# A change to a kernel

A Trainium2 kernel in raw Bass for eight cores. Each change is traced through the code before it is run; then its result is given, and at the end why.

## The reference

~~~python
import math
import jax, jax.numpy as jnp
from jax import lax
import numpy as np
D_MODEL = 2048
BATCH = 4
SEQ = 4096
DEPTH = 1
N_DIFF_HEADS = 6
HEAD_DIM = 128
V_HEAD_DIM = 2 * HEAD_DIM
ATTN_QK_WIDTH = N_DIFF_HEADS * 2 * HEAD_DIM
ATTN_V_WIDTH = N_DIFF_HEADS * V_HEAD_DIM
LAYER_INDEX = 1
LAMBDA_INIT = 0.8 - 0.6 * math.exp(-0.3 * (LAYER_INDEX - 1))
Q_BLOCK = 128
ROPE_THETA = 500000.0
ROT_DIM = HEAD_DIM // 4
N_FOURIER_GROUPS = 4
FOURIER_GROUP_DIM = 128
FOURIER_WIDTH = N_FOURIER_GROUPS * FOURIER_GROUP_DIM
Q_END = ATTN_QK_WIDTH
K_END = Q_END + ATTN_QK_WIDTH
V_END = K_END + ATTN_V_WIDTH
F_END = V_END + FOURIER_WIDTH
GA_END = F_END + D_MODEL
GF_END = GA_END + D_MODEL
IN_WIDTH = GF_END
D_FF = ((8 * D_MODEL // 3 + 255) // 256) * 256
RMS_EPS = 1e-5
kernel_name = "gated_diffattn_fnet_hybrid_block"
def rmsnorm(x, g):
    xf = x.astype(jnp.float32)
    y = xf * lax.rsqrt(jnp.mean(xf * xf, axis=-1, keepdims=True) + RMS_EPS)
    return (y * g.astype(jnp.float32)).astype(x.dtype)
def rope_tables(seq_len, dtype):
    pos = jnp.arange(seq_len, dtype=jnp.float32)
    inv_freq = ROPE_THETA ** (-jnp.arange(0, ROT_DIM, 2, dtype=jnp.float32) / ROT_DIM)
    ang = pos[:, None] * inv_freq[None, :]
    cos = jnp.cos(ang)[None, :, None, None, :].astype(dtype)
    sin = jnp.sin(ang)[None, :, None, None, :].astype(dtype)
    return cos, sin
def partial_rope(x, cos, sin):
    xr, xp = x[..., :ROT_DIM], x[..., ROT_DIM:]
    x1, x2 = xr[..., : ROT_DIM // 2], xr[..., ROT_DIM // 2:]
    rot = jnp.concatenate([x1 * cos - x2 * sin, x2 * cos + x1 * sin], axis=-1)
    return jnp.concatenate([rot, xp], axis=-1)
def diff_attention(q, k, v, lam):
    b, s = q.shape[0], q.shape[1]
    n_blk = s // Q_BLOCK
    scale = 1.0 / math.sqrt(HEAD_DIM)
    qb = jnp.moveaxis(q.reshape(b, n_blk, Q_BLOCK, N_DIFF_HEADS, 2, HEAD_DIM), 1, 0)
    def one_block(qblk):
        sc = jnp.einsum('bqhcd,bkhcd->bhcqk', qblk, k).astype(jnp.float32) * scale
        p = jax.nn.softmax(sc, axis=-1)
        a = (p[:, :, 0] - lam * p[:, :, 1]).astype(v.dtype)
        return jnp.einsum('bhqk,bkhe->bqhe', a, v)
    o = lax.map(one_block, qb)
    return jnp.moveaxis(o, 0, 1).reshape(b, s, N_DIFF_HEADS, V_HEAD_DIM)
def fourier_mix(f):
    ff = jnp.fft.fft2(f.astype(jnp.float32), axes=(1, 3), norm="ortho")
    return jnp.real(ff).astype(f.dtype)
def setup_inputs(seed: int = 0) -> dict:
    key = jax.random.key(seed)
    ks = jax.random.split(key, 16)
    f32 = jnp.float32
    def dense(k, fan_in, fan_out):
        return jax.random.normal(k, (fan_in, fan_out), f32) * fan_in ** -0.5
    return {
        "x": jax.random.normal(ks[0], (BATCH, SEQ, D_MODEL), f32),
        "g_mix": 1.0 + 0.02 * jax.random.normal(ks[1], (D_MODEL,), f32),
        "w_in": dense(ks[2], D_MODEL, IN_WIDTH),
        "lambda_q1": 0.1 * jax.random.normal(ks[3], (HEAD_DIM,), f32),
        "lambda_k1": 0.1 * jax.random.normal(ks[4], (HEAD_DIM,), f32),
        "lambda_q2": 0.1 * jax.random.normal(ks[5], (HEAD_DIM,), f32),
        "lambda_k2": 0.1 * jax.random.normal(ks[6], (HEAD_DIM,), f32),
        "g_subln": 1.0 + 0.02 * jax.random.normal(ks[7], (V_HEAD_DIM,), f32),
        "w_attn_branch": dense(ks[8], ATTN_V_WIDTH, D_MODEL),
        "w_four_branch": dense(ks[9], FOURIER_WIDTH, D_MODEL),
        "w_out": dense(ks[10], D_MODEL, D_MODEL),
        "g_ffn": 1.0 + 0.02 * jax.random.normal(ks[11], (D_MODEL,), f32),
        "w_gate": dense(ks[12], D_MODEL, D_FF),
        "w_up": dense(ks[13], D_MODEL, D_FF),
        "w_down": dense(ks[14], D_FF, D_MODEL),
        "g_final": 1.0 + 0.02 * jax.random.normal(ks[15], (D_MODEL,), f32),
    }
def reference(x, g_mix, w_in, lambda_q1, lambda_k1, lambda_q2, lambda_k2, g_subln,
              w_attn_branch, w_four_branch, w_out, g_ffn, w_gate, w_up, w_down, g_final):
    b, s, _ = x.shape
    cos, sin = rope_tables(s, x.dtype)
    lam = (jnp.exp(jnp.sum(lambda_q1.astype(jnp.float32) * lambda_k1.astype(jnp.float32)))
           - jnp.exp(jnp.sum(lambda_q2.astype(jnp.float32) * lambda_k2.astype(jnp.float32)))
           + LAMBDA_INIT)
    for _ in range(DEPTH):
        h = rmsnorm(x, g_mix)
        z = h @ w_in
        q = z[..., :Q_END].reshape(b, s, N_DIFF_HEADS, 2, HEAD_DIM)
        k = z[..., Q_END:K_END].reshape(b, s, N_DIFF_HEADS, 2, HEAD_DIM)
        v = z[..., K_END:V_END].reshape(b, s, N_DIFF_HEADS, V_HEAD_DIM)
        f = z[..., V_END:F_END].reshape(b, s, N_FOURIER_GROUPS, FOURIER_GROUP_DIM)
        gate_a = jax.nn.sigmoid(z[..., F_END:GA_END])
        gate_f = jax.nn.sigmoid(z[..., GA_END:GF_END])
        q = partial_rope(q, cos, sin)
        k = partial_rope(k, cos, sin)
        o = diff_attention(q, k, v, lam)
        o = rmsnorm(o, g_subln) * (1.0 - LAMBDA_INIT)
        branch_a = o.reshape(b, s, ATTN_V_WIDTH) @ w_attn_branch
        fm = fourier_mix(f).reshape(b, s, FOURIER_WIDTH)
        branch_f = fm @ w_four_branch
        merged = gate_a * branch_a + gate_f * branch_f
        x = x + merged @ w_out
        h2 = rmsnorm(x, g_ffn)
        x = x + (jax.nn.silu(h2 @ w_gate) * (h2 @ w_up)) @ w_down
    return rmsnorm(x, g_final)
~~~

## The kernel

This version passes the check below. Parts that the changes do not touch are left out, as marked.

~~~python
import contextlib
import math
import numpy as np
import ml_dtypes
import concourse.bass as bass
import concourse.mybir as mybir
from concourse.bass_utils import run_bass_kernel_spmd
F32 = mybir.dt.float32
BF16 = mybir.dt.bfloat16
AF = mybir.ActivationFunctionType
ALU = mybir.AluOpType
AX = mybir.AxisListType
D = 2048
S_FULL = 4096
T_OWN = 2048
NH = 6
# ... lines 17 to 35 left out
        key = ('dma', op.sem) if op.is_dma else op.eng
# ... lines 37 to 41 left out
class Sched:
# ... lines 43 to 65 left out
    def _add_wait(self, op, d, kind, force=False):
        w = self.waited[op.eng]
        if d.is_dma:
            key = ('dma', d.sem)
# ... lines 70 to 73 left out
            op.waits.append((key, val, None))
        else:
# ... lines 76 to 83 left out
            op.waits.append((key, None, d))
    def _deps(self, op, reads, writes):
# ... lines 86 to 102 left out
        for d, kind in deps:
            if d is op or (kind == 'waw' and op.is_dma and d.is_dma and op.sem == d.sem):
# ... lines 105 to 114 left out
    def op(self, eng, fn, reads=(), writes=()):
        o = self._new(eng, fn, False, None)
        self._deps(o, reads, writes)
        return o
    def dma(self, eng, fn, reads=(), writes=(), sem=None):
        self.dma_cnt[sem] = self.dma_cnt.get(sem, 0) + 1
        o = self._new(eng, fn, True, sem)
        o.dval = self.dma_cnt[sem]
        self._deps(o, reads, writes)
        return o
# ... lines 125 to 140 left out
    def emit(self):
# ... lines 142 to 148 left out
        with contextlib.ExitStack() as st:
# ... lines 150 to 167 left out
            def _(eng):
                run('pe', eng)
            @block.scalar
            def _(eng):
                run('act', eng)
            @block.vector
            def _(eng):
                run('dve', eng)
            @block.gpsimd
            def _(eng):
                run('pool', eng)
            @block.sync
            def _(eng):
                run('sp', eng)
def build_nc(dbg=False, stop_after=None):
    nc = bass.Bass("TRN2", target_bir_lowering=False)
    S = Sched(nc)
    def din(name, shape):
        return nc.dram_tensor(name, shape, F32, kind="ExternalInput").ap()
    def dscr(name, shape, dt):
        kind = "ExternalOutput" if (dbg and name in dbg) else "Internal"
        return nc.dram_tensor(name, shape, dt, kind=kind).ap()
    xT = din("xT", [16, 128, S_FULL])
    w_z = din("w_z", [68, 128, 16, 128])
# ... lines 192 to 197 left out
    sgn = din("sgn", [128, 1])
# ... lines 199 to 202 left out
    rope_c = din("rope_c", [128, S_FULL])
    rope_s = din("rope_s", [128, S_FULL])
    dft_c = nc.dram_tensor("dft_c", [T_OWN, 1024], BF16, kind="ExternalInput").ap()
    dft_s = nc.dram_tensor("dft_s", [T_OWN, 1024], BF16, kind="ExternalInput").ap()
    dft_cd = din("dft_cd", [128, 4, 128])
    out = nc.dram_tensor("out", [16, 128, T_OWN], F32, kind="ExternalOutput").ap()
    q_scr = dscr("q_scr", [12, 128, T_OWN], BF16)
# ... lines 210 to 215 stand in the diff
    yT_scr = dscr("yT_scr", [4, 128, 4, 512], BF16)
    x2_scr = dscr("x2_scr", [16, 4, 128, 512], F32)
    x3_scr = dscr("x3_scr", [16, 2, 128, 512], F32)
# ... lines 219 to 225 stand in the diff
        S.op('pe', lambda e: e.transpose(out=o, in_=i, identity=idn), reads, writes)
    def act(o, i, func, reads, writes, scale=1.0, bias=None, accum=None):
        kw = {}
        if bias is not None:
            kw['bias'] = bias
        if accum is not None:
            kw['accum_out'] = accum
        S.op('act', lambda e: e.activation(out=o, in_=i, func=func, scale=scale, **kw), reads, writes)
    def tt(eng, o, a, b, op, reads, writes):
        S.op(eng, lambda e: e.tensor_tensor(out=o, in0=a, in1=b, op=op), reads, writes)
    def ts(eng, o, a, s1, s2, op0, op1, reads, writes):
        if s2 is None:
            S.op(eng, lambda e: e.tensor_scalar(out=o, in0=a, scalar1=s1, scalar2=None, op0=op0), reads, writes)
        else:
            S.op(eng, lambda e: e.tensor_scalar(out=o, in0=a, scalar1=s1, scalar2=s2, op0=op0, op1=op1), reads, writes)
    def stt(eng, o, a, s, b, op0, op1, reads, writes):
        S.op(eng, lambda e: e.scalar_tensor_tensor(out=o, in0=a, scalar=s, in1=b, op0=op0, op1=op1), reads, writes)
    def cp(eng, o, i, reads, writes):
        if eng == 'act':
            S.op('act', lambda e: e.copy(out=o, in_=i), reads, writes)
        else:
            S.op(eng, lambda e: e.tensor_copy(out=o, in_=i), reads, writes)
    def recip(o, i, reads, writes):
        S.op('dve', lambda e: e.reciprocal(out=o, in_=i), reads, writes)
    def dma(q, o, i, reads, writes, sem):
        S.dma(q, lambda e: e.dma_start(out=o, in_=i), reads, writes, sem)
    def bcast_rows(ap_row, n):
        return bass.AP(ap_row.tensor, ap_row.offset, [[0, 128], [1, n]])
    def load_kblock(q, tile3, src3, k_tot, t0, tn, reads, writes, sem, ksplit=4):
        for k0 in range(0, k_tot, ksplit):
            k1 = min(k_tot, k0 + ksplit)
            dma(q, tile3[:, k0:k1, :], src3[k0:k1, :, t0:t0 + tn].rearrange("k p t -> p k t"), reads, writes, sem)
    def store_kblock(q, dst3, tile3, k_tot, t0, tn, reads, writes, sem, ksplit=4):
        for k0 in range(0, k_tot, ksplit):
            k1 = min(k_tot, k0 + ksplit)
            dma(q, dst3[k0:k1, :, t0:t0 + tn].rearrange("k p t -> p k t"), tile3[:, k0:k1, :], reads, writes, sem)
    def load_blk(q, tile3, scr4, blk, k_tot, reads, writes, sem, ksplit=8):
        for k0 in range(0, k_tot, ksplit):
            k1 = min(k_tot, k0 + ksplit)
            dma(q, tile3[:, k0:k1, :], scr4[blk, :, k0:k1, :], reads, writes, sem)
    def store_blk(q, scr4, tile3, blk, k_tot, reads, writes, sem, ksplit=8):
        for k0 in range(0, k_tot, ksplit):
            k1 = min(k_tot, k0 + ksplit)
            dma(q, scr4[blk, :, k0:k1, :], tile3[:, k0:k1, :], reads, writes, sem)
    def load_w(tile3, w2, r0, k_tot, c0, cn, writes, sem, ksplit=4):
        for k0 in range(0, k_tot, ksplit):
            k1 = min(k_tot, k0 + ksplit)
            dma('pool', tile3[:, k0:k1, :],
                w2[r0 + k0 * 128:r0 + k1 * 128, c0:c0 + cn].rearrange("(k p) n -> p k n", p=128), [], writes, sem)
    es = contextlib.ExitStack()
    def sb(name, shape, dt):
        return es.enter_context(nc.sbuf_tensor(name, shape, dt))
    def ps(name, shape, dt=F32):
        return es.enter_context(nc.psum_tensor(name, shape, dt))
    phase_tiles = []
    def T(name="t"):
        t = S.tile(name)
        phase_tiles.append(t)
        return t
    def Ts(n, name="t"):
        return [T(name) for _ in range(n)]
    def end_phase():
        nonlocal es
        S.barrier(phase_tiles)
# ... lines 290 to 297 left out
    if not stop('A'):
        hopf = [sb(f"b_h{i}", [128, 8, 2, 1024], F32) for i in range(2)]
        hop = [b[:].rearrange("p k a n -> p (k a n)").bitcast(BF16).rearrange("p (k c n) -> p k c n", k=8, c=8) for b in hopf]
        t_hop = [[Ts(8) for _ in range(8)] for _ in range(2)]
# ... lines 302 to 306 left out
        sqb = [sb(f"b_sq{i}", [128, 512], F32) for i in range(3)]; t_sqb = Ts(3)
        rpb = sb("b_rp", [128, 2, 1024], F32); t_rp = T()
        acc = sb("b_a", [128, 1024], F32); ta = Ts(2)
        gm = sb("b_gm", [128, 16], F32); sg = sb("b_sg", [128, 1], F32); onesb = sb("b_on", [128, 128], F32); epb = sb("b_ep", [128, 1], F32); t_c = T()
        pz = [ps(f"b_pz{i}", [128, 512]) for i in range(8)]; t_pz = Ts(8)
        cnt = {'wr': 0, 'wc': 0, 'out': 0, 'tm': 0, 'sq': 0, 'ws': 0, 'pz': 0}
        def rget(key, bufs, tiles):
            j = cnt[key] % len(bufs)
            cnt[key] += 1
            return bufs[j], tiles[j], f"b_{key}{j}"
        dma('sp', gm[:], g_mix, [], [t_c], 'b_g')
# ... lines 318 to 342 stand in the diff
                bw += [(w_f[0], w_f[1]), (w_f[2], w_f[3])]
            else:
                prev = [x for x in plan[:i] if x[0] == 'u']
                if not prev or prev[-1][2] != m:
                    bw += [(w_z[m[0]], w_z[m[1]])]
        bws = {'i': 0, 'u': 0}
        bslot = {}
        def bw_issue(n=1):
            for _ in range(n):
# ... lines 352 to 356 left out
                for q_ in range(2):
                    dst = b[:, 2 * q_:2 * q_ + 2, :, :].rearrange("p a k n -> p (a k n)")
# ... lines 359 to 361 left out
        def bw_next():
            i = bws['u']
            bws['u'] += 1
            return bslot.pop(i)
# ... lines 366 to 368 left out
            return pz[j], t_pz[j]
        def form_gen(P, hold=()):
            Hf, H, th = hopf[P % 2], hop[P % 2], t_hop[P % 2]
            nx = [0]
            def x_issue(upto, rd=()):
                while nx[0] < min(upto, 16):
                    i = nx[0]
# ... lines 376 to 386 stand in the diff
                    if i == 0:
                        act(acc[:, sl], src, AF.Square, tsrc, [ta[j]])
                    else:
                        b, t, _ = rget('sq', sqb, t_sqb)
                        act(b[:], src, AF.Square, tsrc, [t])
                        if prev is not None:
                            tt('dve', *prev)
                        prev = (acc[:, sl], acc[:, sl], b[:], ALU.add, [t, ta[j]], [ta[j]])
                    yield
            tt('dve', *prev)
            yield
            for j in range(2):
                PR, tpr = pzget()
                S.op('pe', lambda e, PR=PR, j=j: e.matmul(PR[:], lhsT=onesb[:], rhs=acc[:, j * 512:(j + 1) * 512], start=True, stop=True), [t_c, ta[j]], [tpr])
                act(acc[:, j * 512:(j + 1) * 512], PR[:], AF.Ln, [tpr, t_c], [ta[j]], scale=1.0 / D, bias=epb[:, 0:1])
                act(acc[:, j * 512:(j + 1) * 512], acc[:, j * 512:(j + 1) * 512], AF.Exp, [ta[j]], [ta[j]], scale=-0.5)
            yield
            ts('dve', acc[:, 512:1024], acc[:, 512:1024], sg[:, 0:1], None, ALU.mult, None, [ta[1], t_c], [ta[1]])
            for k in range(8):
                t_ = th[k]
                for a in range(2):
                    gk = gm[:, k + 8 * a:k + 8 * a + 1]
                    dst = H[:, k, 4 * a:4 * a + 2, :].rearrange("p c n -> p (c n)")
                    stt('dve', dst, Hf[:, k, a, :], gk, acc[:], ALU.mult, ALU.mult, t_[4 * a:4 * a + 4] + [t_c] + ta, t_[4 * a:4 * a + 4])
                yield
# ... lines 412 to 419 stand in the diff
            if what == 1:
                b, t, _ = rget('ws', wsb, t_ws)
                tt('dve', b[:].rearrange("p k n -> p (k n)"), V[:, 0, :], V[:, 3, :], ALU.add, [tw], [t])
                return {1: (b[:], t)}
            b, t, _ = rget('wc', wcb, t_wc)
            o = b[:].rearrange("p q k n -> p q (k n)")
            if what == 5:
                tt('dve', o, V[:, 0:3:2, :], V[:, 1:4:2, :], ALU.add, [tw], [t])
                return {5: (b[:, 0], t), 2: (b[:, 1], t)}
            tt('dve', o, V[:, 1:3, :], V[:, 3::-3, :], ALU.subtract, [tw], [t])
            return {7: (b[:, 0], t), 6: (b[:, 1], t)}
        def rope(src, tsrc, P, j, dst, tdst):
            pc, tpc, _ = rget('tm', tmb, t_tm)
            px, tpx, _ = rget('tm', tmb, t_tm)
            sl = slice(j * 512, (j + 1) * 512)
# ... lines 435 to 438 left out
        def dest(m, P):
            c0 = P * 1024
# ... lines 441 to 452 left out
        bg = {'g': None, 'rate': 0.0, 'acc': 0.0}
        def step(all_=False):
            bg['acc'] += bg['rate']
            while bg['g'] is not None and (all_ or bg['acc'] >= 1.0):
                bg['acc'] -= 1.0
                try:
                    next(bg['g'])
                except StopIteration:
                    bg['g'] = None
                    bg['acc'] = 0.0
# ... lines 463 to 469 stand in the diff
        for i_, _ in enumerate(form_gen(0)):
            if i_ in (16, 24):
                bw_issue(1)
        units = [i for i, x in enumerate(plan) if x[0] == 'u']
        cur = None
        comb = {}
        rp_cur = [None]
# ... lines 477 to 481 left out
        for i, (kd, P, m) in enumerate(plan):
            H = hop[P % 2]
            th = t_hop[P % 2]
            if kd == 'f':
# ... lines 486 to 488 left out
                for tp_ in range(2):
                    O, tO, so = rget('out', outb, t_out)
                    for q in range(2):
                        sl = slice((tp_ * 2 + q) * 128, (tp_ * 2 + q + 1) * 128)
# ... lines 493 to 505 left out
            ops = {3: (cur[0][:, 0], cur[1]), 4: (cur[0][:, 3], cur[1]), **comb}
            hidx = {2: 0, 5: 5, 1: 3, 3: 7, 4: 4, 6: 2, 7: 6}
            nu = [x for x in units if x > i]
            nxt = None
            fresh = False
            if nu:
                fresh = plan[nu[0]][2] != m
# ... lines 513 to 527 stand in the diff
                rope_load(P)
            B1, B2, B3, B4 = [pzget() for _ in range(4)]
            def prod(n, bk, first):
                Wn, twn = ops[n]
                Pb, tp = bk
                c = hidx[n]
                for k in range(8):
                    mm(Pb[:], Wn[:, k, :], H[:, k, c, :], first and k == 0, k == 7, [twn, th[k][c]], [tp], True)
            X, tX, _ = rget('tm', tmb, t_tm)
            Y, tY, _ = rget('tm', tmb, t_tm)
# ... lines 538 to 583 left out
            for O, tO, so, mi in ((O1, tO1, so1, m[0]), (O2, tO2, so2, m[1])):
                _, dst, td = dest(mi, P)
                late.append(lambda O=O, tO=tO, so=so, dst=dst, td=td: store(O, tO, so, dst, td))
            if nu:
                _, Pn, mn = plan[nu[0]]
                if mn[0] < 24 and mn[0] % 12 < 6 and rp_cur[0] != Pn:
                    rope_load(Pn)
            if nu and fresh:
                bw_issue(1)
                if nxt:
                    cur, comb = nxt, ncomb
                else:
                    cur = None
        for f_ in late:
# ... lines 598 to 631 stand in the diff
        S.op('dve', lambda e: e.reduce_sum(out=lam_s[:, 1:2], in_=lam_w[:, 1, :], axis=AX.X), [t_lam], [t_lam])
        act(lam_s[:, 2:4], lam_s[:, 0:2], AF.Exp, [t_lam], [t_lam])
        tt('dve', lam_s[:, 4:5], lam_s[:, 3:4], lam_s[:, 2:3], ALU.subtract, [t_lam], [t_lam])
        ts('dve', lam_s[:, 5:6], lam_s[:, 4:5], -LAMBDA_INIT, None, ALU.add, None, [t_lam], [t_lam])
        ts('dve', gss[:], gsb[:], 1.0 - LAMBDA_INIT, None, ALU.mult, None, [t_gs], [t_gs])
        neg_lam = lam_s[:, 5:6]
        scale = 1.0 / math.sqrt(128.0)
        csteps = [(h, qb) for h in range(NH) for qb in range(4)]
        def rows_of(i):
            r = [(2 * (i // 4), (i % 4) * 16, 0, 16), (2 * (i // 4), 64 + (i % 4) * 16, 16, 16)]
            a = i * 96
            done_ = 0
            while done_ < 96:
                z, o = (a + done_) // 128, (a + done_) % 128
                n = min(128 - o, 96 - done_)
# ... lines 647 to 756 stand in the diff
        tab = [[sb(f"d_t{i}{w}", [128, 16, 512], BF16) for w in range(2)] for i in range(2)]; t_tab = [Ts(2) for _ in range(2)]
        cdb = sb("d_cd", [128, 4, 128], BF16); cdf = sb("d_cdf", [128, 4, 128], F32); t_cd = T()
        xs_ = [sb(f"d_x{i}", [128, 4, 512], BF16) for i in range(2)]; t_xs_ = Ts(2)
        a2 = [sb(f"d_a{i}", [128, 2, 512], F32) for i in range(2)]; t_a2 = [Ts(2) for _ in range(2)]
        yst = [sb(f"d_y{i}", [128, 2, 512], BF16) for i in range(2)]; t_y = Ts(2)
        pab = [ps(f"d_pab{i}", [128, 512]) for i in range(6)]; t_pab = Ts(6)
        py = [ps(f"d_py{i}", [128, 512]) for i in range(2)]; t_py = Ts(2)
        for c0 in range(0, 16, 8):
            dma('sp', fsb[:, c0:c0 + 8, :], f_scr[c0 * 128:(c0 + 8) * 128, :].rearrange("(c p) n -> p c n", p=128), d_f, [t_f], 'd_f')
        dma('sp', cdf[:], dft_cd, [], [t_cd], 'd_cd')
# ... lines 767 to 774 left out
        for rb in range(2):
            for g in range(4):
                X = xs_[gi % 2]; tX = t_xs_[gi % 2]
                for w in range(2):
                    PP = []
                    for hf in range(2):
                        P = pab[bi % 6]; tp = t_pab[bi % 6]; bi += 1
# ... lines 782 to 799 left out
    K1 = 1024
    BASE = 16512
    def at(name, off, shape, dt):
        return nc.alloc_sbuf_tensor_at(name, shape, dt, offset=BASE + off)
    def rt(name, off, size):
        return S.region(name, off, off + size)
    class Ring:
        def __init__(self, name, off, n, shape, dt, step):
            self.name = name; self.n = n; self.off = off; self.step = step
            self.buf = [at(f"{name}{i}", off + i * step, shape, dt) for i in range(n)]
            self.t = [rt(f"{name}{i}", off + i * step, step) for i in range(n)]
            self.i = 0
        def get(self):
            j = self.i % self.n
            self.i += 1
            return self.buf[j], self.t[j], f"{self.name}{j}"
# ... lines 816 to 822 left out
    CST = 212832 - 1024 - 8 * K1
    g_ffn_s = at("k_gffn", CST, [128, 16], F32)
    g_fin_s = at("k_gfin", CST + 64, [128, 16], F32)
    eps_s = at("k_eps", CST + 128, [128, 1], F32)
    ones_f = at("k_ones", CST + 256, [128, 128], F32)
    t_cst = rt("k_cst", CST, 1024)
    Rb = at("k_R", CST + 1024, [128, 4, 512], F32)
    t_R = [rt("k_R", CST + 1024 + i * 2048, 2048) for i in range(4)]
    dma('sp', g_ffn_s[:], g_ffn, [], [t_cst], 'k_cst')
    dma('sp', g_fin_s[:], g_final, [], [t_cst], 'k_cst')
# ... lines 833 to 839 stand in the diff
    for p in range(2):
        for dc in range(16):
            wq.append((w_o[dc], 16))
    for p in range(2):
        for ff in range(44):
            wq.append((w_gu[ff][:, 0:16, :], 16))
            wq.append((w_gu[ff][:, 16:32, :], 16))
        for dc in range(16):
            wq.append((w_dn[dc][:, 0:16, :], 16))
            wq.append((w_dn[dc][:, 16:32, :], 16))
# ... lines 850 to 865 left out
    for _ in range(6):
        w_issue()
    on_all = at("e_on", 0, [128, 4, 12, 512], BF16)
    y_all = at("e_y", 48 * K1, [128, 4, 4, 512], BF16)
    t_on_ = [rt("e_on", i * 12 * K1, 12 * K1) for i in range(4)]
    t_y_ = [rt("e_y", 48 * K1 + i * 4 * K1, 4 * K1) for i in range(4)]
    mT = at("e_m", 64 * K1, [128, 4, 16, 512], BF16)
    t_mT = [[rt("e_m", 64 * K1 + (tb * 16 + k) * K1, K1) for k in range(16)] for tb in range(4)]
    gring = Ring("eg", 128 * K1, 2, [128, 2, 4, 512], BF16, 8 * K1)
    xring = Ring("ex", 144 * K1, 4, [128, 512], F32, 2 * K1)
# ... lines 876 to 883 stand in the diff
        dma('sp', on_all[:, tb, :, :], oT_scr[tb], [d_oT[tb]], [t_on_[tb]], f"e_on{tb}")
        dma('sp', y_all[:, tb, :, :], yT_scr[tb], [d_yT[tb]], [t_y_[tb]], f"e_y{tb}")
    for dc in range(16):
        W, tw = w_next()
        G, tg = g_cur
        if dc + 1 < 16:
            g_cur = load_gates(dc + 1)
        for tb in range(4):
            PA, tpa = bank()
            PF, tpf = bank()
            for k in range(12):
                mm(PA[:], W[:, k, :], on_all[:, tb, k, :], k == 0, k == 11, [tw, t_on_[tb]], [tpa])
            for k in range(4):
                mm(PF[:], W[:, 12 + k, :], y_all[:, tb, k, :], k == 0, k == 3, [tw, t_y_[tb]], [tpf])
            M1, t1, _ = te.get()
            M2, t2, _ = te.get()
            tt('dve', M1[:], PA[:], G[:, 0, tb, :], ALU.mult, [tpa, tg], [t1])
# ... lines 901 to 906 stand in the diff
    def make_R(tb, pb):
        P, tp = pb
        S.op('pe', lambda e: e.matmul(P[:], lhsT=ones_f[:], rhs=Rb[:, tb, :], start=True, stop=True), [t_cst, t_R[tb]], [tp])
    def fin_R(tb, pb):
        P, tp = pb
        act(Rb[:, tb, :], P[:], AF.Ln, [tp, t_cst], [t_R[tb]], scale=1.0 / D, bias=eps_s[:, 0:1])
        act(Rb[:, tb, :], Rb[:, tb, :], AF.Exp, [t_R[tb]], [t_R[tb]], scale=-0.5)
    def ssq_acc(tb, xv, tx, first, ring):
        if first:
            act(Rb[:, tb, :], xv, AF.Square, [tx], [t_R[tb]])
        else:
            q, tq, _ = ring.get()
# ... lines 919 to 932 left out
    def h_form(p, k):
        th = h_state['t']
        tmpb, t_tb, _ = tmp.get()
# ... lines 936 to 939 left out
        for (kk, j, dst, td) in ((k, 0, B11, th[0][k]), (k + 8, 1, B22, th[1][k]), (k, 1, B12, t_tb), (k + 8, 0, B21, t_tb)):
# ... lines 941 to 957 left out
    for i, (p, dc, j) in enumerate(seq):
# ... lines 959 to 963 left out
        X, tx = xl.pop((p, dc, j))
        P, tp = bank()
# ... lines 966 to 971 left out
        if j == 1:
            w_issue()
            if p == 1:
                if dc == 1:
                    for q in range(2):
                        pb = bank()
# ... lines 978 to 985 left out
    for q in range(2, 4):
        pb = bank()
        make_R(q, pb)
        fin_R(q, pb)
    aT = at("g_a", 64 * K1, [128, 44, 1024], BF16)
    x3T = at("h_x3", 0, [128, 16, 1024], F32)
    fin_q = []
    def fin_one(dc, j):
        v, tv, sv = tmp.get()
# ... lines 995 to 1000 left out
    def combine(g, u, lst):
# ... lines 1002 to 1006 left out
        for n in lst:
            x, y, op, rd = spec[n]
            b, t, _ = wcr.get()
# ... lines 1010 to 1012 left out
    for hf in range(2):
# ... lines 1014 to 1018 left out
        for ff in range(44):
# ... lines 1020 to 1023 left out
            def prod(n, bk, first, last):
                Wn, twn = ops[n]
                P, tp = bk
# ... lines 1027 to 1031 left out
            X, tX, _ = gr.get()
            Y, tY, _ = gr.get()
            Z, tZ, _ = tmp.get()
# ... lines 1035 to 1068 left out
        for dc in range(16):
            ws = [w_next() for _ in range(3)]
            x2b = []
            for j in range(2):
                v, tv, sv = tmp.get()
# ... lines 1074 to 1077 left out
            for j in range(2):
                P, tp = bank()
# ... lines 1080 to 1082 left out
                v, tv = x2b[j]
# ... lines 1084 to 1095 left out
        for j in range(2):
            pb = bank()
# ... lines 1098 to 1102 left out
        for dc in range(16):
# ... lines 1104 to 1189 left out
~~~

## The check

Each version is built for the chip and then run in the instruction-level simulator with its race detector on. The run must end, and the outputs must be finite and agree with the reference within bounds. A version can fail by a data race, a semaphore race, a deadlock, NaN or inf, wrong values, a read of memory that it has not written, or a refusal by the build. The simulator fills memory that was never written with NaN and refuses most reads of bytes that still belong to an earlier tile.

## Change 1, to the kernel above

~~~diff
--- before.py
+++ after.py
@@ -210,6 +210,8 @@
     k_scr = dscr("k_scr", [12, 128, S_FULL], BF16)
     vT_scr = dscr("vT_scr", [12, 128, S_FULL], BF16)
     f_scr = dscr("f_scr", [T_OWN, F_W], BF16)
+    hT_scr = dscr("hT_scr", [2, 128, 16, 512], BF16)
+    z_scr = dscr("z_scr", [32, 2, 128, 512], F32)
     ga_scr = dscr("ga_scr", [4, 128, 16, 512], BF16)
     gf_scr = dscr("gf_scr", [4, 128, 16, 512], BF16)
     oT_scr = dscr("oT_scr", [4, 128, 12, 512], BF16)
@@ -219,7 +221,7 @@
     def dtiles(n):
         return S.tiles(n, "dr")
     d_qT = dtiles(2); d_kT = dtiles(4); d_v = dtiles(4); d_f = dtiles(4)
-    d_ga = dtiles(4); d_gf = dtiles(4); d_oT = dtiles(4); d_yT = dtiles(4)
+    d_hT = dtiles(2); d_z = dtiles(2); d_ga = dtiles(4); d_gf = dtiles(4); d_oT = dtiles(4); d_yT = dtiles(4)
     def mm(o, l, r, st, sp, reads, writes, cont=False):
         S.op('pe', lambda e: e.matmul(o, lhsT=l, rhs=r, start=st, stop=sp, skip_group_check=cont), reads, writes)
     def tr(o, i, idn, reads, writes):
@@ -318,25 +320,27 @@
         dma('sp', sg[:], sgn, [], [t_c], 'b_g')
         S.op('dve', lambda e: e.memset(onesb[:], 1.0), [], [t_c])
         S.op('dve', lambda e: e.memset(epb[:], EPS), [], [t_c])
-        NA = 15
         own = list(range(12))
         for i in range(6):
             own += [12 + 2 * i, 13 + 2 * i]
         own_m = [(2 * i, 2 * i + 1) for i in range(34)]
-        oth_m = [(2 * i, 2 * i + 1) for i in range(6, 18)]
-        def schedule(P0, ms, a, b):
-            n = len(ms)
-            seq_ = [('u', P0, m) for m in ms[:a]]
-            seq_.insert(1, ('f', P0, None))
-            a_ = [('u', P0 + 1, m) for m in ms[:a]]
-            a_.insert(1, ('f', P0 + 1, None))
-            seq_ += a_
-            for m in ms[a:n - b]:
-                seq_ += [('u', P0, m), ('u', P0 + 1, m)]
-            seq_ += [('u', P0, m) for m in ms[n - b:]]
-            seq_ += [('u', P0 + 1, m) for m in ms[n - b:]]
-            return seq_
-        plan = schedule(0, own_m, NA, NA) + schedule(2, oth_m, 12, 0)
+        gates_m = own_m[18:]
+        oth_m = [(2 * i, 2 * i + 1) for i in list(range(12, 18)) + list(range(9, 12)) + list(range(6, 9))]
+        sh_m = own_m[12:16]
+        tail_m = own_m[16:18] + own_m[9:12] + own_m[3:6] + own_m[0:3] + own_m[6:9]
+        plan = [('u', 0, m) for m in gates_m]
+        plan.insert(1, ('f', 0, None))
+        for m in sh_m:
+            plan += [('u', 0, m), ('u', 1, m)]
+        plan.append(('f', 1, None))
+        plan += [('u', 0, m) for m in tail_m]
+        plan += [('u', 1, m) for m in tail_m[::-1]]
+        for P_ in (2, 3):
+            plan += [('u', P_, m) for m in oth_m]
+            plan.append(('f', P_, None))
+        first_of = {}
+        for x in plan:
+            first_of.setdefault(x[1], x)
         bw = []
         for i, (kd, P, m) in enumerate(plan):
             if kd == 'f':
@@ -376,11 +380,13 @@
                     k, a = i % 8, i // 8
                     dma('sp', Hf[:, k, a, :], xT[i, :, P * 1024:(P + 1) * 1024], list(rd), th[k][4 * a:4 * a + 4], f'b_x{P % 2}_{i}')
                     nx[0] += 1
-            x_issue(7, hold)
+            la = 7 if P == 0 else 4
+            x_issue(la, hold)
             prev = None
+            pend = []
             for i in range(16):
                 k, a = i % 8, i // 8
-                x_issue(i + 8)
+                x_issue(i + la + 1)
                 for j in range(2):
                     sl = slice(j * 512, (j + 1) * 512)
                     src, tsrc = Hf[:, k, a, sl], th[k][4 * a + 2 * j:4 * a + 2 * j + 2]
@@ -412,8 +418,20 @@
                 Hk = H[:, k, :, :]
                 tt('dve', Hk[:, 3, :], Hk[:, 0, :], Hk[:, 5, :], ALU.add, [t_[0], t_[5]], [t_[3]])
                 tt('dve', Hk[:, 2:7:4, :], Hk[:, 0:6:5, :], Hk[:, 1:5:3, :], ALU.add, [t_[0], t_[1], t_[4], t_[5]], [t_[2], t_[6]])
-                tt('dve', Hk[:, 7:3:-3, :], Hk[:, 1:5:3, :], Hk[:, 5::-5, :], ALU.subtract, [t_[0], t_[1], t_[4], t_[5]], [t_[7], t_[4]])
+                def last(Hk=Hk, t_=t_):
+                    tt('dve', Hk[:, 7:3:-3, :], Hk[:, 1:5:3, :], Hk[:, 5::-5, :], ALU.subtract, [t_[0], t_[1], t_[4], t_[5]], [t_[7], t_[4]])
+                if P == 1:
+                    for a in range(2):
+                        dma('sp', hT_scr[:, :, k + 8 * a, :].rearrange("t p n -> p t n"), Hk[:, 4 * a:4 * a + 2, :], t_[4 * a:4 * a + 2], d_hT, f'b_hs{k % 2}')
+                    pend.append(last)
+                    if len(pend) > 2:
+                        pend.pop(0)()
+                else:
+                    last()
                 yield
+            for f_ in pend:
+                f_()
+            yield
         def combine_b(w, what):
             W, tw = w
             V = W[:].rearrange("p q k n -> p q (k n)")
@@ -463,7 +481,7 @@
         def start_form(P, n, hold=()):
             step(True)
             bg['g'] = form_gen(P, hold)
-            bg['rate'] = 51.0 / (4 * n - 3)
+            bg['rate'] = 52.0 / (4 * n - 3)
             bg['acc'] = 1.0
             step()
         bw_issue(1)
@@ -513,15 +531,14 @@
                 if fresh and not any(plan[q][0] == 'f' for q in range(i, nu[0])):
                     nxt = bw_next()
             ncomb = {}
-            if P % 2 == 1 and m == (own_m if P == 1 else oth_m)[0]:
+            if (kd, P, m) == first_of[P]:
                 step(True)
-            if i == units[0]:
-                start_form(1, NA - 1, (t_hop[0][7][4],))
-            elif P == 1 and m == own_m[-NA]:
-                start_form(2, NA)
-            elif P == 2 and m == oth_m[0]:
-                step(True)
-                start_form(3, 12)
+                if P == 0:
+                    start_form(1, 15, (t_hop[0][7][4],))
+                elif P == 2:
+                    start_form(3, 12)
+            if P == 1 and m == tail_m[-1]:
+                start_form(2, 13)
             kinds = (dest(m[0], P)[0], dest(m[1], P)[0])
             is_rope = kinds[0] in ('q', 'k') and (m[0] % 12) < 6
             if is_rope and rp_cur[0] != P:
@@ -598,34 +615,41 @@
             f_()
         end_phase()
     if not stop('A') and not stop('B'):
-        kT = [sb(f"c_k{i}", [128, 2, S_FULL], BF16) for i in range(2)]; t_k = Ts(2)
-        vh = [sb(f"c_v{i}", [128, 32, 256], BF16) for i in range(2)]; t_v = Ts(2)
+        kT = [sb(f"c_k{i}", [128, 2, S_FULL], BF16) for i in range(2)]; t_k = [Ts(2) for _ in range(2)]
+        vb = sb("c_v", [128, 32, 256], BF16); t_v = Ts(4)
         qh = [sb(f"c_q{i}", [128, 2, 512], BF16) for i in range(2)]; t_q = Ts(2)
+        p1b = [sb(f"c_p1{i}", [128, S_FULL], BF16) for i in range(3)]; t_p1 = [Ts(2) for _ in range(3)]
+        p2b = [sb(f"c_p2{i}", [128, S_FULL], BF16) for i in range(2)]; t_p2 = [Ts(2) for _ in range(2)]
+        aT = [sb(f"c_a{i}", [128, 32, 512], BF16) for i in range(2)]; t_aT = [[Ts(4) for _ in range(2)] for _ in range(2)]
+        hg = sb("c_h", [128, 16, 512], BF16); t_hg = T()
+        wg = [sb(f"c_w{i}", [128, 16, 128], BF16) for i in range(3)]; t_wg = Ts(3)
+        zo = [sb(f"c_z{i}", [128, 512], F32) for i in range(3)]; t_zo = Ts(3)
+        lac = [sb(f"c_l{i}", [128, 2, 4], F32) for i in range(2)]; t_lac = Ts(2)
+        rl = [sb(f"c_r{i}", [128, 4], F32) for i in range(2)]; t_rl = Ts(2)
         ones = sb("c_ones", [128, 128], BF16); t_ones = T()
-        pT4 = sb("c_p4", [128, 8, 512], BF16); t_p = Ts(8)
-        gs2 = [sb(f"c_gs2{i}", [128, 2, 512], BF16) for i in range(2)]; t_gs2 = Ts(2)
-        gs1 = [sb(f"c_gs1{i}", [128, 512], BF16) for i in range(2)]; t_gs1 = Ts(2)
         lam_in = sb("c_lam", [128, 4, 128], F32); t_lam = T()
         lam_w = sb("c_lamw", [128, 2, 128], F32)
         lam_s = sb("c_lams", [128, 8], F32)
         gsb = sb("c_gs", [128, 2], F32); gss = sb("c_gss", [128, 2], F32); t_gs = T()
         epsb = sb("c_eps", [128, 1], F32)
-        rr = sb("c_rr", [128, 512], F32); t_rr = T()
-        oa = sb("c_oa", [128, 2, 512], F32); t_oa = T()
-        ob = sb("c_ob", [128, 2, 512], F32); t_ob = T()
         oo = sb("c_oo", [128, 2, 512], F32); t_oo = T()
         sq = sb("c_sq", [128, 2, 512], BF16); t_sq = T()
         rstd = sb("c_rstd", [128, 512], F32); t_rstd = T()
-        ssb = sb("c_ssb", [128, 512], F32); t_ssb = T()
+        sgc = sb("c_sg", [128, 1], F32)
         on = [sb(f"c_on{i}", [128, 2, 512], BF16) for i in range(2)]; t_on = Ts(2)
-        psc = [ps(f"c_sc{i}", [128, 512]) for i in range(3)]; t_sc = Ts(3)
-        pacc = [[ps(f"c_acc{s}{j}", [128, 512]) for j in range(2)] for s in range(2)]
-        t_acc = [Ts(2) for _ in range(2)]
-        psm = ps("c_psm", [128, 512]); t_psm = T()
+        psc = [ps(f"c_sc{i}", [128, 1024]) for i in range(2)]; t_sc = Ts(2)
+        pacc = [ps(f"c_acc{j}", [128, 512]) for j in range(2)]; t_acc = Ts(2)
+        pg = [ps(f"c_pg{j}", [128, 512]) for j in range(2)]; t_pg = Ts(2)
+        pgi = [0]
+        def pgget():
+            j = pgi[0] % 2
+            pgi[0] += 1
+            return pg[j], t_pg[j]
         S.op('dve', lambda e: e.memset(ones[:], 1.0), [], [t_ones])
         S.op('dve', lambda e: e.memset(epsb[:], EPS), [], [t_gs])
         dma('sp', lam_in[:].rearrange("p a b -> p (a b)"), bass.AP(lams.tensor, 0, [[0, 128], [1, 512]]), [], [t_lam], 'c_lam')
         dma('sp', gsb[:], g_sub, [], [t_gs], 'c_gs')
+        dma('sp', sgc[:], sgn, [], [t_gs], 'c_gs')
         tt('dve', lam_w[:, 0, :], lam_in[:, 0, :], lam_in[:, 1, :], ALU.mult, [t_lam], [t_lam])
         tt('dve', lam_w[:, 1, :], lam_in[:, 2, :], lam_in[:, 3, :], ALU.mult, [t_lam], [t_lam])
         S.op('dve', lambda e: e.reduce_sum(out=lam_s[:, 0:1], in_=lam_w[:, 0, :], axis=AX.X), [t_lam], [t_lam])
@@ -647,110 +671,154 @@
                 r.append((2 * z + 1 if z < 3 else 6 + z - 3, o, 32 + done_, n))
                 done_ += n
             return r
-        def c_load_kv(h):
+        def c_load_k(h):
             b = h % 2
             for c in range(2):
                 for (m, o, p0, n) in rows_of(2 * h + c):
-                    dma('sp', kT[b][p0:p0 + n, c, :], k_scr[m, o:o + n, :], d_kT, [t_k[b]], f'c_k{b}')
-            for c0 in range(0, 32, 8):
-                S.dma('sp', lambda e, c0=c0: e.dma_start_transpose(out=vh[b][:, c0:c0 + 8, :], in_=vT_scr[2 * h:2 * h + 2, :, c0 * 128:(c0 + 8) * 128].rearrange("a p n -> (a p) n")),
-                      d_v, [t_v[b]], f'c_v{b}')
+                    dma('sp', kT[b][p0:p0 + n, c, :], k_scr[m, o:o + n, :], d_kT, [t_k[b][c]], f'b_x1_{4 + 2 * b + c}')
+        def c_load_v(h, j):
+            S.dma('sp', lambda e: e.dma_start_transpose(out=vb[:, 8 * j:8 * j + 8, :], in_=vT_scr[2 * h:2 * h + 2, :, j * 1024:(j + 1) * 1024].rearrange("a p n -> (a p) n")),
+                  d_v, [t_v[j]], f'b_x1_{j}')
         def c_load_q(si):
             h, qb = csteps[si]
             for c in range(2):
                 for (m, o, p0, n) in rows_of(2 * h + c):
                     dma('sp', qh[si % 2][p0:p0 + n, c, :], q_scr[m, o:o + n, qb * 512:(qb + 1) * 512], [d_qT[qb // 2]], [t_q[si % 2]], f'c_q{si % 2}')
-        c_load_kv(0)
-        c_load_q(0)
-        items = [(si, c, kc) for si in range(len(csteps)) for c in range(2) for kc in range(32)]
-        def rec_S(i):
-            si, c, kc = items[i]
+        NG = len(csteps) * 32
+        def rec_S(G):
+            si, r = G // 32, G % 32
+            qt, c, ch = r // 8, (r // 4) % 2, r % 4
+            h = csteps[si][0]
+            for n in range(2):
+                k0 = ch * 1024 + n * 512
+                mm(psc[G % 2][:, n * 512:(n + 1) * 512], qh[si % 2][:, c, qt * 128:(qt + 1) * 128], kT[h % 2][:, c, k0:k0 + 512], True, True,
+                   [t_k[h % 2][c], t_q[si % 2]], [t_sc[G % 2]])
+        def rec_exp(G):
+            it, r = G // 8, G % 8
+            c, ch = r // 4, r % 4
+            P, tp = (p1b[it % 3], t_p1[it % 3]) if c == 0 else (p2b[it % 2], t_p2[it % 2])
+            act(P[:, ch * 1024:(ch + 1) * 1024], psc[G % 2][:], AF.Exp, [t_sc[G % 2]], [tp[ch // 2], t_lac[it % 2]], scale=scale,
+                accum=lac[it % 2][:, c, ch:ch + 1])
+        def combine_p(it):
+            si, qt = it // 4, it % 4
+            L, tL = lac[it % 2], t_lac[it % 2]
+            R, tR = rl[it % 2], t_rl[it % 2]
+            P1, tp1 = p1b[it % 3], t_p1[it % 3]
+            P2, tp2 = p2b[it % 2], t_p2[it % 2]
+            S.op('dve', lambda e: e.reduce_sum(out=R[:, 0:2], in_=L[:], axis=AX.X), [tL], [tR])
+            recip(R[:, 2:4], R[:, 0:2], [tR], [tR])
+            ts('dve', R[:, 3:4], R[:, 3:4], neg_lam, None, ALU.mult, None, [tR, t_lam], [tR])
+            for hf in range(2):
+                sl = slice(hf * 2048, (hf + 1) * 2048)
+                ts('dve', P2[:, sl], P2[:, sl], R[:, 3:4], None, ALU.mult, None, [tR, tp2[hf]], [tp2[hf]])
+                ts('dve', P1[:, sl], P1[:, sl], R[:, 2:3], None, ALU.mult, None, [tR, tp1[hf]], [tp1[hf]])
+                tt('dve', P1[:, sl], P1[:, sl], P2[:, sl], ALU.add, [tp1[hf], tp2[hf]], [tp1[hf]])
+                A, tA = aT[si % 2], t_aT[si % 2][hf][qt]
+                S.dma('sp', lambda e, A=A, P1=P1, sl=sl, hf=hf, qt=qt: e.dma_start_transpose(out=A[:, 16 * hf:16 * hf + 16, qt * 128:(qt + 1) * 128], in_=P1[:, sl]),
+                      [tp1[hf]], [tA], f'b_x0_{(si % 2) * 8 + qt * 2 + hf}')
+        def pv_gen(si):
             h, qb = csteps[si]
-            mm(psc[i % 3][:], kT[h % 2][:, c, kc * 128:(kc + 1) * 128], qh[si % 2][:, c, :], True, True,
-               [t_k[h % 2], t_q[si % 2]], [t_sc[i % 3]])
-        def epi1a(si):
+            A, tA = aT[si % 2], t_aT[si % 2]
+            for kc in range(32):
+                for j in range(2):
+                    mm(pacc[j][:], vb[:, kc, j * 128:(j + 1) * 128], A[:, kc, :], kc == 0, kc == 31, [t_v[kc // 8]] + tA[kc // 16], [t_acc[j]])
+                    yield 1
+                if qb == 3 and h + 1 < NH and kc % 8 == 7:
+                    c_load_v(h + 1, kc // 8)
             for j in range(2):
-                stt('dve', oo[:, j, :], ob[:, j, :], neg_lam, oa[:, j, :], ALU.mult, ALU.add, [t_ob, t_oa, t_lam], [t_oo])
-        def epi1b(si):
-            act(sq[:].rearrange("p a b -> p (a b)"), oo[:].rearrange("p a b -> p (a b)"), AF.Square, [t_oo], [t_sq])
-        def epi2a(si, pb, tpb):
+                cp('dve', oo[:, j, :], pacc[j][:], [t_acc[j]], [t_oo])
+            tt('dve', sq[:].rearrange("p a b -> p (a b)"), oo[:].rearrange("p a b -> p (a b)"), oo[:].rearrange("p a b -> p (a b)"), ALU.mult, [t_oo], [t_sq])
+            epi.append([si, 6])
+        epi = []
+        def epilogue(si):
+            h, qb = csteps[si]
+            PB, tpb = pgget()
             for j in range(2):
-                mm(pb[:], ones[:], sq[:, j, :], j == 0, j == 1, [t_ones, t_sq], [tpb])
-            cp('dve', ssb[:], pb[:], [tpb], [t_ssb])
-        def epi2b(si):
-            act(rstd[:], ssb[:], AF.Ln, [t_ssb, t_gs], [t_rstd], scale=1.0 / 256.0, bias=epsb[:, 0:1])
+                mm(PB[:], ones[:], sq[:, j, :], j == 0, j == 1, [t_ones, t_sq], [tpb])
+            act(rstd[:], PB[:], AF.Ln, [tpb, t_gs], [t_rstd], scale=1.0 / 256.0, bias=epsb[:, 0:1])
             act(rstd[:], rstd[:], AF.Exp, [t_rstd], [t_rstd], scale=-0.5)
-        def epi2c(si):
-            h, qb = csteps[si]
             ON = on[si % 2]; ton = t_on[si % 2]
             for j in range(2):
                 stt('dve', ON[:, j, :], oo[:, j, :], gss[:, j:j + 1], rstd[:], ALU.mult, ALU.mult, [t_oo, t_gs, t_rstd], [ton])
             dma('sp', oT_scr[qb, :, 2 * h:2 * h + 2, :], ON[:], [ton], [d_oT[qb]], f'c_st{si % 2}')
-        def evac_a(si, c):
-            act(rr[:], psm[:], AF.Ln, [t_psm], [t_rr])
-            act(rr[:], rr[:], AF.Exp, [t_rr], [t_rr], scale=-1.0)
-        def evac_b(si, c):
-            dst = oa if c == 0 else ob
-            tdst = t_oa if c == 0 else t_ob
-            for j in range(2):
-                tt('dve', dst[:, j, :], pacc[c][j][:], rr[:], ALU.mult, [t_acc[c][j], t_rr], [tdst])
+        gl = [(b, m) for b in range(2) for m in range(32)]
+        gst = {'w': 0}
+        def gw_issue():
+            i = gst['w']
+            if i < len(gl):
+                gst['w'] += 1
+                dma('pool', wg[i % 3][:], w_z[36 + gl[i][1]], [], [t_wg[i % 3]], f'b_wr{i % 3}')
+        def hg_load(b):
+            dma('sp', hg[:], hT_scr[b], d_hT, [t_hg], 'c_h')
+        def gate_gen():
+            for i, (b, m) in enumerate(gl):
+                PG, tpg = pgget()
+                for k in range(16):
+                    mm(PG[:], wg[i % 3][:, k, :], hg[:, k, :], k == 0, k == 15, [t_wg[i % 3], t_hg], [tpg])
+                    if k < 15:
+                        yield
+                gw_issue()
+                Z, tZ = zo[i % 3], t_zo[i % 3]
+                if b == 0:
+                    cp('dve', Z[:], PG[:], [tpg], [tZ])
+                else:
+                    ts('dve', Z[:], PG[:], sgc[:, 0:1], None, ALU.mult, None, [tpg, t_gs], [tZ])
+                dma('sp', z_scr[m, b], Z[:], [tZ], [d_z[b]], f'b_x1_{8 + i % 3}')
+                if m == 31 and b == 0:
+                    hg_load(1)
+                    for _ in range(20):
+                        yield 1
+                yield
+        c_load_k(0)
+        c_load_q(0)
+        hg_load(0)
+        for j in range(4):
+            c_load_v(0, j)
+        for _ in range(3):
+            gw_issue()
+        gates = gate_gen()
+        pvq = []
+        gacc = 0.0
+        pacc_ = 0.0
+        LAG = 12
         rec_S(0)
-        rec_S(1)
-        n_items = len(items)
-        pending_evac = None
-        pending_ones = None
-        for i, (si, c, kc) in enumerate(items):
+        for G in range(NG):
+            si, r = G // 32, G % 32
             h, qb = csteps[si]
-            if i + 2 < n_items:
-                rec_S(i + 2)
-            slot = i % 8
-            PT = pT4[:, slot, :]; tpp = t_p[slot]
-            V = vh[h % 2]; tv = t_v[h % 2]
-            ACC = pacc[c]; tacc = t_acc[c]
-            act(PT, psc[i % 3][:], AF.Exp, [t_sc[i % 3]], [tpp], scale=scale)
-            mm(ACC[0][:], V[:, kc, 0:128], PT, kc == 0, kc == 31, [tv, tpp], [tacc[0]])
-            mm(ACC[1][:], V[:, kc, 128:256], PT, kc == 0, kc == 31, [tv, tpp], [tacc[1]])
-            if c == 0 and kc == 0:
-                if qb == 0 and h + 1 < NH:
-                    c_load_kv(h + 1)
+            if G + 1 < NG:
+                rec_S(G + 1)
+            rec_exp(G)
+            if r == 1:
+                if qb == 1 and h + 1 < NH:
+                    c_load_k(h + 1)
                 if si + 1 < len(csteps):
                     c_load_q(si + 1)
-            if kc % 4 == 1 and pending_ones is not None:
-                pending_ones(); pending_ones = None
-            if kc == 4 and pending_evac is not None:
-                evac_a(*pending_evac)
-            if kc == 6 and pending_evac is not None:
-                evac_b(*pending_evac); pending_evac = None
-            if kc % 4 == 3:
-                base = slot - 3
-                gp = (kc // 4) % 2
-                tgrp = [t_p[base + u] for u in range(4)]
-                tt('dve', gs2[gp][:], pT4[:, base:base + 2, :], pT4[:, base + 2:base + 4, :], ALU.add, tgrp, [t_gs2[gp]])
-                tt('dve', gs1[gp][:], gs2[gp][:, 0, :], gs2[gp][:, 1, :], ALU.add, [t_gs2[gp]], [t_gs1[gp]])
-                def ones_mm(gp=gp, kc=kc):
-                    mm(psm[:], ones[:], gs1[gp][:], kc == 3, kc == 31, [t_ones, t_gs1[gp]], [t_psm])
-                pending_ones = ones_mm
-            if kc == 31:
-                pending_evac = (si, c)
-            if si > 0 and c == 0:
-                if kc == 9:
-                    epi1a(si - 1)
-                elif kc == 14:
-                    epi1b(si - 1)
-                elif kc == 20:
-                    epi2a(si - 1, psc[i % 3], t_sc[i % 3])
-                elif kc == 26:
-                    epi2b(si - 1)
-                elif kc == 30:
-                    epi2c(si - 1)
-        pending_ones()
-        evac_a(*pending_evac)
-        evac_b(*pending_evac)
-        epi1a(len(csteps) - 1)
-        epi1b(len(csteps) - 1)
-        epi2a(len(csteps) - 1, psc[0], t_sc[0])
-        epi2b(len(csteps) - 1)
-        epi2c(len(csteps) - 1)
+            if r % 8 == 7:
+                combine_p(G // 8)
+            if r == LAG and si > 0:
+                pvq.append(pv_gen(si - 1))
+            pacc_ += 2.5 if pvq else 0.0
+            gacc += 3.36 - (2.5 if pvq else 0.0)
+            while pvq and pacc_ >= 1.0:
+                pacc_ -= 1.0
+                if next(pvq[0], None) is None:
+                    pvq.pop(0)
+                    pacc_ = 0.0
+            while gacc >= 1.0:
+                gacc -= 1.0
+                next(gates, None)
+            for e_ in list(epi):
+                e_[1] -= 1
+                if e_[1] <= 0:
+                    epilogue(e_[0])
+                    epi.remove(e_)
+        for _ in gates:
+            pass
+        for g_ in pvq + [pv_gen(len(csteps) - 1)]:
+            for _ in g_:
+                pass
+        for e_ in epi:
+            epilogue(e_[0])
         end_phase()
     if not stop('A') and not stop('B') and not stop('C'):
         fsb = sb("d_f", [128, 16, 512], BF16); t_f = T()
@@ -833,7 +901,8 @@
     S.op('dve', lambda e: e.memset(ones_f[:], 1.0), [], [t_cst])
     S.op('dve', lambda e: e.memset(eps_s[:], EPS), [], [t_cst])
     wring = Ring("wr", 152 * K1, 6, [128, 16, 128], BF16, 4 * K1)
-    tmp = Ring("tm", 190 * K1, 4, [128, 512], F32, 2 * K1)
+    zt = at("ez", 190 * K1, [128, 2, 2, 512], F32)
+    t_zt = [rt("ez", (190 + 4 * i) * K1, 4 * K1) for i in range(2)]
     wq = []
     for dc in range(16):
         wq.append((w_af[dc], 16))
@@ -876,8 +945,12 @@
     te = Ring("te", 176 * K1, 7, [128, 512], F32, 2 * K1)
     def load_gates(dc):
         b, t, s = gring.get()
-        dma('sp', b[:, 0, :, :], ga_scr[:, :, dc, :].rearrange("t p n -> p t n"), d_ga, [t], s)
-        dma('sp', b[:, 1, :, :], gf_scr[:, :, dc, :].rearrange("t p n -> p t n"), d_gf, [t], s)
+        dma('sp', b[:, 0, 0:2, :], ga_scr[0:2, :, dc, :].rearrange("t p n -> p t n"), d_ga, [t], s)
+        dma('sp', b[:, 1, 0:2, :], gf_scr[0:2, :, dc, :].rearrange("t p n -> p t n"), d_gf, [t], s)
+        for w in range(2):
+            dma('sp', zt[:, w, :, :], z_scr[16 * w + dc].rearrange("t p n -> p t n"), d_z, [t_zt[w]], f"ez{w}")
+        for w in range(2):
+            act(b[:, w, 2:4, :].rearrange("p t n -> p (t n)"), zt[:, w, :, :].rearrange("p t n -> p (t n)"), AF.Sigmoid, [t_zt[w]], [t])
         return b, t
     g_cur = load_gates(0)
     for tb in range(4):
@@ -901,6 +974,7 @@
             tt('dve', M2[:], PF[:], G[:, 1, tb, :], ALU.mult, [tpf, tg], [t2])
             tt('dve', mT[:, tb, dc, :], M1[:], M2[:], ALU.add, [t1, t2], [t_mT[tb][dc]])
         w_issue()
+    tmp = Ring("tm", 190 * K1, 4, [128, 512], F32, 2 * K1)
     d_x2t = [[S.tile("x2") for _ in range(4)] for _ in range(16)]
     d_x3t = [[S.tile("x3") for _ in range(2)] for _ in range(16)]
     d_outt = []
~~~

### Trace

1. Hunks in order.
- DRAM: adds `hT_scr` [2,128,16,512] and `z_scr` [32,2,128,512], with tiles `d_hT` and `d_z`.
- Plan of phase B: the gates (`own_m[18:]`) run only for P=0; P order and tails change; `first_of` is added.
- `form_gen`: look-ahead `la`; for P=1 stores to `hT_scr` on sems `b_hs0/1`, with deferred `last`; one extra yield, and rate 52.
- Start of forms: now keyed on `first_of` and `tail_m[-1]`.
- Phase C allocations: P buffers, transposed `aT`, `hg`, `wg`, `zo`, two-bank `psc`, two `pacc`, two `pg`.
- Phase C body: q on partitions, exp with `accum`, DVE combine, DMA transposes, PV generator, gate generator, epilogue list `epi`.
- Phase E: `zt` at 190 K, sigmoid of z loads, `tmp` ring created later.

2. Plan. P=0 runs 16 gate units with `('f',0)` second, then four shared pairs, `('f',1)`, and 14 tail units for P=0. P=1 then runs the tail reversed. `tail_m` holds 2+3+3+3+3 = 14, the shared part 4 and the gates 16, giving 34 for P=0. `first_of[1]` is `('u',1,own_m[12])`, where `step(True)` finishes form 1 before use. Form 2 overwrites `hop[0]` from the first P=1 tail unit, after all P=0 units. Form 3 overwrites `hop[1]` at the first P=2 unit, after P=1. The weight stays the same across the P0/P1 turn, and `fresh` is false there. The `f` branch's weight issue is left out, so nothing is claimed of it.

3. `hT_scr` stores. Is c=4 stored before `last` overwrites it? The store reads `t_[4*a:4*a+2]`, so a=1 covers c=4,5. `last(k)` is called after the store of k+2 is recorded, and writes `t_[4]`, so it must wait for the store of k. Could k+2's increments on the same `b_hs` satisfy it early? Both write `d_hT`; only same-sem waw is skipped, so k+1 (other sem) waits for k, and k+2 waits for k+1. Increments cannot mix. Block t is c%2, row k+8a: it matches `w_z`'s k index. The second half carries the factor `sg`, and the gate code multiplies b=1 by `sgc`.

4. Phase C SBUF in KiB: kT 32, vb 16, qh 4, p1b 24, p2b 16, aT 64, hg 16, wg 12, zo 6, ones 0.25, lam_in 2, lam_w 1, oo 4, sq 2, rstd 2, on 4, total 205.25 = 210176 bytes. The small tensors at 32 bytes each add 288: 210464. The fixed layout reaches 212832 above BASE, so about 2.3 KiB remain. PSUM: psc 2x2, pacc 2, pg 2, eight banks. Each matmul slice of 512 stays in one bank.

5. QK and softmax. G=0: si 0, qt 0, c 0, ch 0, `psc[0]`. G=1 uses `psc[1]`; `rec_S(2)` waits on the exp of G=0 through `t_sc[0]`. `accum` writes `lac[it%2][:, c, ch]`, eight columns over G=0..7, and `combine_p(0)` at G=7 reduces [128,2,4] to [128,2]. `lac[0]` is next written at G=16, after that reader. It is assumed that the accumulator output replaces its column; the Trainium skill says only that it sums along the free dimension.

6. Transposes. P1 [128,2048] becomes A [128,16,128]: same index form as the V load. Multiple of 16 partitions, 2-byte dtype, SBUF destination, 32-byte aligned starts. The Trainium skill's DMA page warns that transposes from two streams corrupt each other; every one here is issued on 'sp', so there is a single stream. Each `b_x0_*` sem has one use per two si.

7. PV order. `pv_gen(si-1)` enters at r=12, and 2.5 steps per G. It has 64 yields and a 65th call that runs the tail copies. 65/2.5 = 26 trips, so it finishes at r=12+25-32 = 5 of the next si. `combine_p` first writes that `aT` slot at r=7, later in program order. V chunk j for the next head is loaded after kc=8j+7, with the WAR on `t_v[j]`; the next head's PV is generated later. K for h+1 loads at qb=1, when the other buffer's last reader is long recorded.

8. Epilogue in the loop. The tail writes `oo` and `sq`, then `epi.append([si, 6])`. It appears at r=5, the countdown starts the same trip, and `epilogue` runs at r=10. The next write of `oo` is about 22 trips later. One `oo`, one user at a time here.

9. Epilogue at the end. What is open when the main loop stops? `csteps` has 24 entries, so the last si is 23. `pv_gen(22)` is appended at si=23, r=12. Trips r=12..31 are 20, and 20*2.5 = 50 calls, short of 65. So `pvq` still holds `pv_gen(22)`, and `epi` is empty.

10. Then `for g_ in pvq + [pv_gen(len(csteps) - 1)]:` drains both. `pv_gen(22)` finishes: `oo`, `sq` hold step 22, `epi` = [[22,6]]. No epilogue is called inside this loop. `pv_gen(23)` follows: `cp('dve', oo[:, j, :], pacc[j][:], ...)` overwrites `oo`, and `sq` is recomputed, `epi` = [[22,6],[23,6]].

11. Only then `for e_ in epi: epilogue(e_[0])`. `epilogue(22)` reads `oo` and `sq` of step 23, and stores them to `oT_scr[2, :, 10:12, :]`. Does anything restore step 22? `oo` and `sq` are single tensors and nothing saves them. Step 22's result is lost. The tile tracker orders these accesses to `oo` and `sq` by program order, so no race is reported on them, and all bytes are finite.

12. Size: for block 2 of every core, head 5 gets the output of block 3's queries. Attention is query-dependent with scores of order one, and `rmsnorm` rescales each row to order one, so the replaced part differs by a large fraction. One head of six over 512 of 2048 tokens gives roughly a tenth or more of relative error in those tokens, well above bf16 noise. The bounds themselves are not printed.

13. Gates. `pg` is shared by `epilogue` and `gate_gen`: an open gate group on bank j, the epilogue takes the other, and the next gate returns to j after its evacuation. `wg[i%3]` is refilled after its last matmul. `hg_load(1)` follows all b=0 reads. Weights load on 'pool', which allows the F32 to BF16 cast. Everything is recorded in one program order, so a wait cycle does not appear.

14. Phase E. `te` ends at 176+14 = 190 K, `zt` covers 190..198 K, and CST is 203616 bytes, above 202752. Its regions overlap `tmp`, which is created after the last `zt` read and tracked by address. `z_scr[16*w+dc]` matches gates 36+m, with 16 per kind; entries t=0,1 go to tb 2,3.

15. Weighing: no earlier hazard is found in the printed lines. The lost `oo` of step 22 is certain on every schedule, and finite. The forecast is wrong values; the remaining doubt is how loose the bounds are.

Verdict before the run: it gives wrong values (chance of passing: 10 in 100).

### Result

The version gave wrong values.

~~~text
output 0 (4, 4096, 2048): relative error 1.153e-01 (under 2e-2 is asked for); farthest at (2, 1088, 830): 1.5536813735961914 for 0.30948492884635925
~~~

## Trying a fix

Steps 9 to 11 found this fault. The reported row (2, 1088, 830) fits: if a core's tokens are contiguous, as is likely, 1088 // 512 is block 2, the block of step 22, whose output is lost. The 1.153e-01 over the 2e-2 limit matches step 12's size estimate.

~~~diff
--- before.py
+++ after.py
@@ -818,6 +818,6 @@
             for _ in g_:
                 pass
-        for e_ in epi:
-            epilogue(e_[0])
+            while epi:
+                epilogue(epi.pop(0)[0])
         end_phase()
     if not stop('A') and not stop('B') and not stop('C'):
~~~

Each drained generator is now followed by its epilogue, so step 22 is stored before `pv_gen(23)` writes `oo` and `sq`. The tile tracker orders those writes after the epilogue's reads. The gates are already drained, so both `pg` banks are free, and no space is added. The remaining risk is a second error hidden under the first, in the gate path or in left-out lines; none is found in the printed ones. Chance of passing: 90 in 100.

The patched version passed the check.

The run confirms the cause and that nothing else fails the check; the patched version was not run on a chip. The patch cures the fault. The contiguous token layout is a guess at left-out lines. "matches step 12's size estimate" goes too far: step 12 estimates only block 2's tokens.

## Why change 1 failed

The deciding rule comes from the code: dependencies follow recorded order, so a consumer recorded after the second write of `oo` and `sq` is correctly ordered to read the wrong data. Before the change, the epilogue calls at kc 9 to 30 of the next step were recorded before that step's own `epi1a` rewrote `oo`; only the last step's epilogue was left for after the loop. A chip would compute the same wrong block.

The trace in hindsight. The forecast was right and by the real cause. Steps 9 to 11 decided it. One number is false: step 8 says that the next write of `oo` is "about 22 trips later"; from r=10 to r=5 of the next step is 27 trips, which leaves its conclusion standing. Step 5 rested on an assumption about the accumulator output, and step 12 estimated the size of the error without knowing the bounds. The result settles that the error exceeds the bound, and the patched version shows that the accumulator use, the gate path and the `zt` overlap pass the check. No second fault was named, and none showed.

To carry over. When a software-pipelined loop defers a consumer of a reused buffer, count the producer's calls left at loop exit and walk the drain code, checking that each deferred consumer is recorded before the next producer overwrites the buffer.
